# Transformer trunk: gated recurrence, windowed attention, feed-forward and per-layer embedding gates

A Trainium2 kernel in raw Bass, and a series of changes to it. Each change is traced through the code, then its result is given.

SP streams weights into `w_raw`; ACT rounds each tile into `w_hi`, DVE forms the remainder `w_lo`, and PE multiplies in three passes per k, into `bank` 0 to 3 in `pair`. In the first layer a loop over heads 1 to 7 lets PE project head i while it runs the recurrence of head i - 1 in banks 4 to 7, one `recur` step after each k, with ACT, DVE and Pool evaluating gates, decays, masks and the normalised readout. Finished heads land in `mid_hi` and `mid_lo`, and `mid_ready` lets the output projection of round `R_WO` start on them. The second layer runs windowed attention over 16 query heads as a software pipeline over n, with `scores` and `stat` double-buffered. All ordering between engines comes from counted semaphores such as `unit_done`, `k_r`, `g_r`, `pta_r` and `pv_done`.

## The inputs

The reference program's inputs, by name, type and shape:

~~~text
x: float32 [1, 512, 1024]
p: float32 [2, 1, 512, 256]
a_w_in: float32 [1, 1024, 4096]
a_lower_bound: float32 [2, 1024]
a_norm_gain: float32 [1, 128]
a_w_out: float32 [1, 1024, 1024]
kv_w: float32 [1024, 512]
kv_b: float32 [512]
b_w_q: float32 [1, 1024, 1024]
b_b_q: float32 [1, 1024]
b_sinks: float32 [1, 16]
b_w_out: float32 [1, 1024, 1024]
b_b_out: float32 [1, 1024]
ffn_w_gate_up: float32 [2, 1024, 5632]
ffn_w_down: float32 [2, 2816, 1024]
ple_w_up: float32 [2, 256, 1024]
ple_w_gate: float32 [2, 1024, 1024]
ple_b_gate: float32 [2, 1024]
ln_gain: float32 [2, 3, 1024]
ln_bias: float32 [2, 3, 1024]
~~~

## The kernel

This version passes the check below. Parts that the changes do not touch are left out, as marked.

~~~python
from contextlib import ExitStack
import concourse.bass as bass
from concourse import mybir
F32 = mybir.dt.float32
F32R = mybir.dt.float32r
BF16 = mybir.dt.bfloat16
U16 = mybir.dt.uint16
ALU = mybir.AluOpType
ACT = mybir.ActivationFunctionType
AX_X = mybir.AxisListType.X
P = 128
def yoco_trunk(nc, x_in, p_in, a_w_in, a_lb, a_gain, a_w_out, kv_w, kv_b, w_q, b_q, sinks, w_o, b_o,
               w_gu, w_dn, w_up, w_gate, b_gate, ln_g, ln_b, out):
    S, D = x_in.shape[1:]
    NT = D // P
    TT = S // P
    HEADS = NT
    KVD = kv_w.shape[1] // 2
    KVH, HD = 4, 64
    G = D // HD // KVH
    QH = KVH * G
    WIN = P
    F = w_dn.shape[1]
    PT = w_up.shape[1] // P
    LAYERS = w_gu.shape[0]
    ALPHA = (2.0 * LAYERS) ** 0.25
    QSCALE = float(P) ** -0.5
    ASCALE = float(HD) ** -0.5
    LEVELS = P.bit_length() - 1
    FT = F // P
    PARTS = [8, 8, FT - 16]
    KMAX = NT + PT
    HALF = S // 2
    FAR = 1e30
    assert S == 512 and TT == 4 and NT == 8 and PARTS[2] % 2 == 0
    SPLIT_AT = {0: 1, 2: 2, 6: 3, 10: 4}
    RESULT = [(2 * hf + t, side) for hf in range(2) for side in range(2) for t in range(2)]
    R_HG = 0
    R_WO = R_HG + HEADS
    at = R_WO + NT // 4
    R_GU, R_DN, R_PLE = [], [], []
    for layer in range(LAYERS):
        if layer == 1:
            R_KV = at
            R_Q = R_KV + 1
            R_AO = R_Q + 2
# ... lines 47 to 55 left out
    ROUNDS = at
    M_HG, M_GU, M_AT = 0, [[8, 16, 24], [38, 46, 54]], 30
    with ExitStack() as ctx:
        def sb(name, shape, dt=F32):
            return ctx.enter_context(nc.sbuf_tensor(name, shape, dt))
        def sem(name):
            return ctx.enter_context(nc.semaphore(name))
        bank = ctx.enter_context(nc.psum_tensor("bank", [P, 8, S], F32))
# ... lines 64 to 83 left out
        def carve(words):
            taken[0] += words
            assert taken[0] <= 12288
            return arena[:, taken[0] - words:taken[0]]
# ... lines 88 to 101 left out
        v_all = carve(TT * KVD).rearrange("p (b v) -> p b v", b=TT)
        dist = carve(TT * 2 * WIN)
        shared = taken[0]
        scores = [carve(TT * 2 * WIN).rearrange("p (b s) -> p b s", b=TT) for _ in range(2)]
        p_t = carve(TT * 2 * WIN).rearrange("p (b h t) -> p b h t", b=TT, h=2)
        q_s = [carve(S) for _ in range(2)]
        v_cols = p_t[:, :, :, :].rearrange("p b h t -> p (b h t)").rearrange("p (u t) -> p u t", u=2)
        taken[0] = shared
        sq = [carve(S) for _ in range(2)]
        act_t = [carve(S) for _ in range(2)]
        hid = [carve(S) for _ in range(2)]
        sum_y, sum_sq, mean, mean_sq, var, rstd = (carve(S) for _ in range(6))
        out_rows = arena[:, 0:TT * D].rearrange("p (t d) -> p t d", t=TT)
        C_G, C_B = 0, LAYERS * 3 * NT
        C_KV = 2 * LAYERS * 3 * NT
        C_BQ = C_KV + 2 * KVD // P
        C_BO = C_BQ + NT
        N_A = C_BO + NT
        C_PG = N_A
        C_LB = C_PG + LAYERS * NT
        C_NG = C_LB + 2 * NT
        N_ALL = C_NG + 1
        w_landed = [sem(f"w_landed{s}") for s in range(4)]
        up_landed = [sem(f"up_landed{s}") for s in range(4)]
        w_hi_ready, w_lo_ready = sem("w_hi_ready"), sem("w_lo_ready")
# ... lines 127 to 162 left out
        def freed(r):
            return r - (HEADS - 1)
        def x_before(n):
            return NT + 2 * NT * n
        def half(hf):
            return slice(hf * HALF, (hf + 1) * HALF)
        def f32(ap):
            return ap.bitcast(F32)
        def second(ap, l):
            return ap.rearrange("p (b two r) -> p b two r", two=2, r=1 << l)[:, :, 1, :]
        def first(ap, l):
            return ap.rearrange("p (b two r) -> p b two r", two=2, r=1 << l)[:, :, 0, :]
        def totals(l, which):
            t = tot[l].rearrange("p (b two) -> p b two", two=2)[:, :, which:which + 1]
            return t.to_broadcast([P, S >> (l + 1), 1 << l])
        @block.sync
        def _(sp):
# ... lines 180 to 190 left out
            sp.dma_start(vec_rows[C_LB - N_A:C_NG - N_A, 1, :], a_lb.rearrange("l (t p) -> (l t) p", p=P)
                         ).then_inc(vecs_landed, 16)
            sp.dma_start(vec_rows[C_NG - N_A:N_ALL - N_A, 1, :], a_gain).then_inc(vecs_landed, 16)
            sp.dma_start(x_rows, x_in.rearrange("b (t p) d -> p (b t) d", p=P)).then_inc(rows_landed, 16)
            def load(r, par, u, src, kt):
# ... lines 196 to 200 left out
            def tile_of(w, n, k0, kt):
                return w[k0 * P:(k0 + kt) * P, bass.ds(n, P)].rearrange("(k p) n -> p k n", p=P)
            def square(r, w):
                for i in range(2):
                    for s in range(4):
                        load(r + i, s // 2, s % 2, tile_of(w, (4 * i + s) * P, 0, NT), NT)
            def head_units(h):
                for s in range(4):
                    load(h, s // 2, s % 2, tile_of(a_w_in[0], s * D + h * P, 0, NT), NT)
            head_units(0)
            sp.dma_start(p_rows[:, :, :], p_in[0].rearrange("b (t p) d -> p (b t) d", p=P)).then_inc(p_landed[0], 16)
            sp.dma_start(sink[:, :], sinks[0:1, :].to_broadcast([P, QH])).then_inc(sink_landed, 16)
            with sp.Fori(1, HEADS) as h:
                head_units(h)
# ... lines 215 to 248 left out
        def _(pool):
# ... lines 250 to 266 left out
            for l in range(LEVELS):
                pool.affine_select(out=lvl_m[l], in_=lvl_m[l], compare_op=ALU.is_ge, fill=0.0,
                                   base=(1 << l) - 1, pattern=[[0, TT], [2 << l, 64 >> l], [0, 1 << l]],
                                   channel_multiplier=-1).then_inc(masks, 1)
            def head(h):
                pool.wait_ge(k_r, h + 1)
                if not isinstance(h, int):
                    pool.wait_ge(pe_kt, h)
                    pool.wait_ge(st_r, 3 * h)
                for l in range(LEVELS):
                    if l == 0:
                        pool.wait_ge(f_r, h + 1)
                    else:
                        pool.wait_ge(tot_r, LEVELS * h + l)
                    pair = tot[l].rearrange("p (b two) -> p b two", two=2)
                    pool.tensor_tensor(tot[l + 1], pair[:, :, 0], pair[:, :, 1], ALU.mult).then_inc(tot_r, 1)
                    if l == 0:
                        pool.tensor_copy(k_dec, k_raw).then_inc(kd0_r, 1)
# ... lines 285 to 293 left out
            for n in range(3 * LAYERS):
                centre(n)
                if n == 0:
# ... lines 297 to 299 left out
                    pool.iota(dist, pattern=[[0, TT], [-1, 2 * WIN]], base=WIN, channel_multiplier=1,
                              allow_small_or_imprecise_dtypes=True).then_inc(far_ready, 1)
                    pool.wait_ge(far_ready, 2)
                    pool.affine_select(out=dist, in_=dist, compare_op=ALU.is_ge, fill=FAR, base=WIN,
# ... lines 304 to 312 left out
        def _(act):
            def split_hi(r, par, kt):
                for u in range(2):
                    s = 2 * par + u
                    act.wait_ge(w_landed[s], 16 * (r + 1))
                    if kt > NT:
                        layer = R_PLE.index(r if r in R_PLE else r - 1)
                        act.wait_ge(up_landed[s], 16 * (2 * layer + r - R_PLE[layer] + 1))
                    if not (isinstance(r, int) and r == 0):
                        act.wait_ge(unit_done, 4 * r + 2 * par - 2)
                    act.activation(w_hi[:, s, 0:kt * P], w_raw[:, s, 0:kt * P], ACT.Copy).then_inc(w_hi_ready, 1)
            split_hi(0, 0, NT)
            act.wait_ge(lb_ready, 1)
            act.activation(lbs[:, 0, :], lbs[:, 2, :], ACT.Sigmoid).then_inc(lb_ready, 1)
            for k in range(NT):
                act.wait_ge(x_f32, k + 1)
                act.activation(x_hi[:, k, :], x[:, k, :], ACT.Copy).then_inc(x_hi_ready, 1)
            def embedding_hi(layer):
                for k in range(PT):
                    act.wait_ge(turned, 1 + NT + PT * layer + k + 1)
                    act.activation(pe_hi[:, k, :], bank[:, 4 + k, :], ACT.Copy).then_inc(p_hi_ready, 1)
            embedding_hi(0)
            def project(i):
                act.wait_ge(unit_done, 4 * i + 2)
                act.activation(s_q, bank[:, 0, :], ACT.Sigmoid).then_inc(sq_r, 1)
                act.activation(s_f, bank[:, 1, :], ACT.Sigmoid).then_inc(sf_r, 1)
                act.activation(s_n, bank[:, 1, :], ACT.Sigmoid, scale=-1.0).then_inc(sn_r, 1)
            def project_vg(i):
                act.wait_ge(unit_done, 4 * i + 4)
                act.activation(v_t, bank[:, 2, :], ACT.Copy).then_inc(vt_r, 1)
                act.activation(s_g, bank[:, 3, :], ACT.Sigmoid).then_inc(sg_r, 1)
            def keys(h):
                act.wait_ge(pe_kt, h + 1)
                act.activation(kd_row[:, :, :], bank[:, 6, 0:3 * P].rearrange("p (c k) -> p c k", c=3), ACT.Copy
                               ).then_inc(kt_r, 1)
            def readout(h):
                act.wait_ge(pe_o, h + 1)
                act.activation(o_sq, bank[:, 6, :], ACT.Square).then_inc(osq_r, 1)
                act.activation(o_row, bank[:, 6, :], ACT.Copy).then_inc(orow_r, 1)
                act.wait_ge(pe_ms, h + 1)
                act.activation(o_rms, bank[:, 7, :], ACT.Sqrt, bias=eps_rms).then_inc(rms_r, 1)
            def mixed(h):
                act.wait_ge(og_r, h + 1)
                act.activation(mid_hi[:, bass.ds(h, 1), :].rearrange("p a s -> p (a s)"), o_g, ACT.Copy
                               ).then_inc(oh_r, 1)
            eps_rms = vec[:, N_ALL:N_ALL + 1]
            split_hi(0, 1, NT)
            split_hi(1, 0, NT)
            project(0)
            project_vg(0)
            with act.Fori(1, HEADS) as i:
                split_hi(i, 1, NT)
                split_hi(i + 1, 0, NT)
                act.wait_ge(q_r, i)
                act.wait_ge(k_r, i)
                project(i)
                keys(i - 1)
                readout(i - 1)
                act.wait_ge(pe_vtr, i)
                act.wait_ge(g_r, i)
                project_vg(i)
                mixed(i - 1)
            split_hi(R_WO, 1, NT)
            keys(HEADS - 1)
            readout(HEADS - 1)
            mixed(HEADS - 1)
            def squares(n, r, par):
                pp = 2 * r + par
                if pp == NT // 2 - 1:
                    act.activation(vec[0:1, N_ALL + 1 + n:N_ALL + 2 + n], eps_rms[0:1, :], ACT.Sqrt)
                for u in range(2 if pp < NT // 2 - 1 else 1):
                    j = 2 * pp + u
                    act.wait_ge(y_r, (NT + 1) * n + j + 1)
                    if pp == 1:
                        act.wait_ge(sumsq_r, 6 * n + 1)
                    elif pp > 1:
                        act.wait_ge(sumsq_r, 6 * n + 2 * pp - 2 + u)
                    act.activation(sq[u], x[:, j, :], ACT.Square).then_inc(sq_done, 1)
            def norm(n, take_half=None):
# ... lines 392 to 398 left out
                def deviation(hf):
                    act.wait_ge(mean_r, 2 * n + hf + 1)
                    act.activation(mean_sq[:, half(hf)], mean[:, half(hf)], ACT.Square).then_inc(msq_r, 1)
                    act.wait_ge(var_r, 4 * n + 2 * hf + 2)
                    act.activation(rstd[:, half(hf)], var[:, half(hf)], ACT.Sqrt).then_inc(std_r, 1)
                def apply(hf, ks):
                    for k in ks:
                        c = NT * n + k
# ... lines 407 to 430 left out
            def hidden(layer, part, i, par):
# ... lines 432 to 436 left out
                act.activation(mid_hi[:, bass.ds(2 * i + par, 1), :].rearrange("p a s -> p (a s)"), hid[par],
                               ACT.Copy).then_inc(hhi_r[layer], 1)
            def last_tile(to, hf, r, n, func, bias):
                if hf == 0:
# ... lines 441 to 458 left out
            for layer in range(LAYERS):
                if layer == 1:
# ... lines 461 to 463 left out
                    for u in range(2):
                        for side in range(2):
                            at_ = slice(HD * side, HD * side + HD)
                            ins = act.activation(k_pad[at_, 2 * u + side, WIN:], bank[at_, u, :], ACT.Identity,
                                                 bias=vec[at_, C_KV + u:C_KV + u + 1])
                            ins.then_inc(bank_free[0] if u and side else k_w, 1)
                    split_hi(R_Q, 0, NT)
                    act.wait_ge(unit_done, 4 * R_KV + 4)
                    for u in range(2):
                        act.activation(v_cols[:, u, :], bank[:, 2 + u, :], ACT.Identity,
                                       bias=vec[:, C_KV + 2 + u:C_KV + 3 + u]
                                       ).then_inc(bank_free[1] if u else v_w, 1)
                    for n in range(QH + 3):
                        if n in SPLIT_AT:
                            g = SPLIT_AT[n]
                            split_hi(R_Q + g // 2, g % 2, NT)
                        if 2 <= n < QH + 2:
                            act.wait_ge(t_done, n - 1)
                            if n > 2:
                                act.wait_ge(pv_done, n - 2)
                            act.activation(p_t[:, 0:2, :, :].rearrange("p b h t -> p (b h t)"), bank[:, 4, :],
                                           ACT.Copy).then_inc(pta_r, 1)
                        if n < QH:
                            b = n % 2
                            act.wait_ge(nmx_r, n + 1)
                            act.activation(stat[:, b, 3, :], stat[:, b, 1, :], ACT.Exp, bias=sink[:, n:n + 1])
                            for blk in range(TT):
                                ins = act.activation(scores[b][:, blk, :], scores[b][:, blk, :], ACT.Exp,
                                                     bias=stat[:, b, 1, blk:blk + 1],
                                                     accum_out=stat[:, b, 2, blk:blk + 1])
                            ins.then_inc(exp_r, 1)
                        if n >= 3 and (n - 3) % 2 == 1:
                            t = (n - 3) // 2
                            act.wait_ge(pv_done, 2 * t + 2)
                            act.activation(mid_hi[:, t, :], bank[:, 6, :], ACT.Copy).then_inc(ohi_r, 1)
                    def project_out(i, par):
                        r = R_AO + i
                        for u in range(2):
# ... lines 502 to 507 left out
                            act.activation(act_t[u], bank[:, 2 * par + u, :], ACT.Identity,
                                           bias=vec[:, C_BO + j:C_BO + j + 1]).then_inc(biased, 1)
                        squares(3, i, par)
                    def project_last(hf):
                        if hf == 0:
                            act.wait_ge(y_r, (NT + 1) * 3 + NT - 2)
                        last_tile(act_t[1], hf, R_AO + 1, 3, ACT.Identity, vec[:, C_BO + NT - 1:C_BO + NT]
                                  ).then_inc(biased, 1)
# ... lines 516 to 520 left out
                    def gate_up(i, next_kt):
                        split_hi(r + i, 1, NT)
                        hidden(layer, part, i, 0)
                        split_hi(r + i + 1, 0, next_kt)
                        hidden(layer, part, i, 1)
# ... lines 526 to 532 left out
                def embed(i, par):
                    gate(layer, i, par)
                    squares(3 * layer + 2, i, par)
                def gate_last(hf):
                    c = C_PG + NT * layer + NT - 1
                    last_tile(act_t[1], hf, R_PLE[layer] + 1, 3 * layer + 2, ACT.Sigmoid, vec[:, c:c + 1]
                              ).then_inc(gate_r, 1)
# ... lines 540 to 542 left out
        def _(dve):
            def split_lo(r, par, kt):
                for u in range(2):
                    s = 2 * par + u
                    dve.wait_ge(w_hi_ready, 4 * r + s + 1)
                    dve.tensor_tensor(w_lo[:, s, 0:kt * P], w_raw[:, s, 0:kt * P], f32(w_hi[:, s, 0:kt * P]),
                                      ALU.subtract).then_inc(w_lo_ready, 1)
            dve.memset(vec[:, N_ALL:N_ALL + 1], 1e-6)
            dve.wait_ge(turned, 1)
            dve.tensor_copy(vec[:, 0:N_A], bank[:, 4, 0:N_A])
            dve.tensor_copy(vec[:, N_A:N_ALL], bank[:, 4, P:P + N_ALL - N_A]).then_inc(turn_read, 1)
            dve.wait_ge(turn_read, 1)
            dve.tensor_tensor(lbs[:, 2, :], vec[:, C_LB:C_LB + NT], vec[:, C_LB + NT:C_LB + 2 * NT], ALU.subtract
                              ).then_inc(lb_ready, 1)
            for k in range(NT):
                dve.wait_ge(turned, 2 + k)
                dve.tensor_copy(x[:, k, :], bank[:, 4 + (k + 1) % 4, :]).then_inc(x_f32, 1)
                dve.wait_ge(x_hi_ready, k + 1)
                dve.tensor_tensor(x_lo[:, k, :], x[:, k, :], f32(x_hi[:, k, :]), ALU.subtract).then_inc(x_ready, 1)
            split_lo(0, 0, NT)
            dve.wait_ge(lb_ready, 2)
            dve.tensor_scalar(lbs[:, 1, :], lbs[:, 0, :], -1.0, 1.0, ALU.mult, ALU.add).then_inc(lb_ready, 1)
            def embedding_lo(layer):
                for k in range(PT):
                    dve.wait_ge(p_hi_ready, PT * layer + k + 1)
                    dve.tensor_tensor(pe_lo[:, k, :], bank[:, 4 + k, :], f32(pe_hi[:, k, :]), ALU.subtract
                                      ).then_inc(p_lo_ready, 1)
# ... lines 570 to 572 left out
            def project(i):
                dve.wait_ge(sq_r, i + 1)
                dve.scalar_tensor_tensor(q_t, bank[:, 0, :], QSCALE, s_q, ALU.mult, ALU.mult).then_inc(q_r, 1)
                dve.wait_ge(sf_r, i + 1)
                dve.tensor_scalar(f_t, s_f, lbs[:, 1, bass.ds(i, 1)], lbs[:, 0, bass.ds(i, 1)], ALU.mult, ALU.add
                                  ).then_inc(f_r, 1)
                dve.wait_ge(sn_r, i + 1)
                dve.tensor_scalar(k_raw, s_n, lbs[:, 1, bass.ds(i, 1)], None, ALU.mult).then_inc(k_r, 1)
            def gate_of(i):
                dve.wait_ge(sg_r, i + 1)
                dve.tensor_tensor(g_t, bank[:, 3, :], s_g, ALU.mult).then_inc(g_r, 1)
            def query(i):
                dve.wait_ge(q_r, i + 1)
                dve.wait_ge(f_r, i + 1)
                dve.tensor_tensor(q_dec, q_t, f_t, ALU.mult).then_inc(qd_r, 1)
            def scores_of(h):
                dve.wait_ge(pe_diag, h + 1)
                dve.tensor_copy(v_row[:, :, :].rearrange("p c v -> p (c v)"), bank[:, 6, :]).then_inc(vrow_r, 1)
                dve.copy_predicated(a_mat, eye_m.bitcast(U16), bank[:, 7, :]).then_inc(a_r, 1)
                dve.wait_ge(kd0_r, h + 1)
                for l in range(LEVELS):
                    dve.wait_ge(pe_lvl, LEVELS * h + l + 1)
                    dve.wait_ge(a_r, (LEVELS + 1) * h + l + 2)
                    if l:
                        dve.wait_ge(tot_r, LEVELS * h + l)
                        dve.wait_ge(kd_r, LEVELS * h + l)
                    dve.wait_ge(qd_r, (LEVELS + 1) * h + l + 1)
                    dve.tensor_tensor(second(q_dec, l), second(q_dec, l), totals(l, 0), ALU.mult).then_inc(qd_r, 1)
                    dve.tensor_tensor(first(k_dec, l), first(k_dec, l), totals(l, 1), ALU.mult).then_inc(kd_r, 1)
                    shape = "p (b r) -> p b r"
                    dve.copy_predicated(second(a_mat, l), lvl_m[l].bitcast(U16).rearrange(shape, r=1 << l),
                                        bank[:, 4 + l % 2, 0:S // 2].rearrange(shape, r=1 << l)).then_inc(a_r, 1)
            def states(h):
                dve.wait_ge(pe_ds, h + 1)
                dve.wait_ge(tot_r, LEVELS * h + LEVELS)
                term = bank[:, 7, 0:3 * P].rearrange("p (c v) -> p c v", c=3)
                dve.tensor_copy(state[:, 0, :], term[:, 0, :]).then_inc(st_r, 1)
                for c in (1, 2):
                    dve.wait_ge(st_r, 3 * h + c)
                    dve.scalar_tensor_tensor(state[:, c, :], state[:, c - 1, :], tot[LEVELS][:, c:c + 1],
                                             term[:, c, :], ALU.mult, ALU.add).then_inc(st_r, 1)
            def readout(h):
                dve.wait_ge(rms_r, h + 1)
                dve.reciprocal(o_inv, o_rms).then_inc(oinv_r, 1)
                dve.wait_ge(oinv_r, h + 1)
                dve.tensor_tensor(o_n, o_row, o_inv, ALU.mult).then_inc(on_r, 1)
                dve.wait_ge(on_r, h + 1)
                dve.scalar_tensor_tensor(o_g, o_n, vec[:, C_NG:C_NG + 1], g_t, ALU.mult, ALU.mult
                                         ).then_inc(og_r, 1)
                dve.wait_ge(oh_r, h + 1)
                at_ = bass.ds(h, 1)
                dve.tensor_tensor(mid_lo[:, at_, :].rearrange("p a s -> p (a s)"), o_g,
                                  f32(mid_hi[:, at_, :]).rearrange("p a s -> p (a s)"), ALU.subtract
                                  ).then_inc(mid_ready, 1)
            split_lo(0, 1, NT)
            dve.wait_ge(masks, 2 + 3 * LEVELS)
            split_lo(1, 0, NT)
            project(0)
            query(0)
            gate_of(0)
            with dve.Fori(1, HEADS) as i:
                split_lo(i, 1, NT)
                scores_of(i - 1)
                split_lo(i + 1, 0, NT)
                dve.wait_ge(pe_diag, i)
                project(i)
                states(i - 1)
                dve.wait_ge(pe_o, i)
                query(i)
                readout(i - 1)
                gate_of(i)
            dve.wait_ge(k_r, HEADS)
            dve.engine_nop().then_inc(bank_free[0], 1)
            dve.wait_ge(g_r, HEADS)
            dve.engine_nop().then_inc(bank_free[1], 1)
            split_lo(R_WO, 1, NT)
            scores_of(HEADS - 1)
            states(HEADS - 1)
            readout(HEADS - 1)
            def sums(n, i, par):
                pp = 2 * i + par
                j = 2 * pp
                us = range(2 if pp < NT // 2 - 1 else 1)
                dve.wait_ge(y_r, (NT + 1) * n + j + len(us))
                if pp == 0:
                    dve.tensor_tensor(sum_y, x[:, 0, :], x[:, 1, :], ALU.add).then_inc(sumy_r, 1)
                    dve.wait_ge(sq_done, (NT + 1) * n + 2)
                    dve.tensor_tensor(sum_sq, sq[0], sq[1], ALU.add).then_inc(sumsq_r, 1)
                else:
                    for u in us:
                        dve.wait_ge(sumy_r, 6 * n + 2 * pp - 1 + u)
                        dve.tensor_tensor(sum_y, sum_y, x[:, j + u, :], ALU.add).then_inc(sumy_r, 1)
                    for u in us:
                        dve.wait_ge(sq_done, (NT + 1) * n + j + u + 1)
                        dve.wait_ge(sumsq_r, 6 * n + 2 * pp - 1 + u)
                        dve.tensor_tensor(sum_sq, sum_sq, sq[u], ALU.add).then_inc(sumsq_r, 1)
            def free_bank(par):
                dve.engine_nop().then_inc(bank_free[par], 1)
            def norm(n, take_half):
# ... lines 672 to 680 left out
                def invert(hf):
                    dve.wait_ge(std_r, 2 * n + hf + 1)
                    dve.reciprocal(rstd[:, half(hf)], rstd[:, half(hf)]).then_inc(rstd_r, 1)
                    dve.wait_ge(rstd_r, 2 * n + hf + 1)
                def low(hf, k):
                    if n < 3 * LAYERS - 1:
                        dve.wait_ge(x_hi_ready, x_before(n) + NT * hf + k + 1)
                        dve.tensor_tensor(x_lo[:, k, half(hf)], x[:, k, half(hf)], f32(x_hi[:, k, half(hf)]),
                                          ALU.subtract).then_inc(x_ready, 1)
                def scale(hf, k):
                    dve.wait_ge(cen_r, 2 * NT * n + NT * hf + k + 1)
                    dve.tensor_tensor(x[:, k, half(hf)], x[:, k, half(hf)], rstd[:, half(hf)], ALU.mult
                                      ).then_inc(nrm_r, 1)
# ... lines 694 to 739 left out
            def add_half(n, r, scale):
                def take(hf):
# ... lines 742 to 746 left out
                    dve.scalar_tensor_tensor(at_, at_, scale, bank[:, 3 if hf == 0 else 0, 0:HALF],
                                             ALU.mult, ALU.add).then_inc(y_r, 1)
                return take
            def hidden(layer, part, i, par):
# ... lines 751 to 757 left out
                dve.tensor_tensor(mid_lo[:, at_, :].rearrange("p a s -> p (a s)"), hid[par],
                                  f32(mid_hi[:, at_, :]).rearrange("p a s -> p (a s)"), ALU.subtract
                                  ).then_inc(mid_ready, 1)
            rounds(R_WO, 2, NT, NT, add_to_stream(0, R_WO, ALPHA, True), begun=True)
            norm(0, add_half(0, R_WO + 1, ALPHA))
            for layer in range(LAYERS):
                if layer == 1:
# ... lines 765 to 777 left out
                    dve.wait_ge(sink_landed, 16)
                    def query_tile(j):
                        dve.wait_ge(unit_done, 4 * R_Q + j + 1)
                        dve.tensor_scalar(q_s[j % 2], bank[:, 7, :], vec[:, C_BQ + j:C_BQ + j + 1], ASCALE,
                                          ALU.add, ALU.mult).then_inc(q_ok, 1)
                        if j % 2:
                            free_bank(j // 2 % 2)
                    query_tile(0)
                    for n in range(QH + 3):
# ... lines 787 to 789 left out
                        if n < QH:
                            slope = 2.0 ** (-8.0 * (n + 1) / QH)
                            dve.wait_ge(s_done, n + 1)
                            if n >= 2:
                                dve.wait_ge(t_done, n - 1)
                            dve.scalar_tensor_tensor(scores[b].rearrange("p b s -> p (b s)"), dist, -slope,
                                                     bank[:, 2 * b:2 * b + 2, :].rearrange("p a s -> p (a s)"),
                                                     ALU.mult, ALU.add).then_inc(sc_r, 1)
                            dve.wait_ge(sc_r, n + 1)
                            dve.tensor_reduce(stat[:, b, 0, :], scores[b], AX_X, ALU.max).then_inc(mx_r, 1)
                            dve.wait_ge(mx_r, n + 1)
                            dve.tensor_scalar(stat[:, b, 1, :], stat[:, b, 0, :], sink[:, n:n + 1], -1.0,
                                              ALU.max, ALU.mult).then_inc(nmx_r, 1)
                        if 2 <= n < QH + 2:
                            dve.wait_ge(t_done, n - 1)
                            if n > 2:
                                dve.wait_ge(pv_done, n - 2)
                            dve.tensor_copy(p_t[:, 2:4, :, :].rearrange("p b h t -> p (b h t)"), bank[:, 5, :]
                                            ).then_inc(ptb_r, 1)
                        if 1 <= n <= QH:
# ... lines 810 to 813 left out
                            dve.wait_ge(den_r, m + 1)
                            dve.reciprocal(stat[:, c, 4, :], stat[:, c, 3, :]).then_inc(rden_r, 1)
                            dve.wait_ge(rden_r, m + 1)
                            for blk in range(TT):
# ... lines 818 to 820 left out
                        if n >= 3 and (n - 3) % 2 == 1:
                            t = (n - 3) // 2
                            dve.wait_ge(ohi_r, t + 1)
                            dve.tensor_tensor(mid_lo[:, t, :], bank[:, 6, :], f32(mid_hi[:, t, :]),
                                              ALU.subtract).then_inc(mid_ready, 1)
                        if n % 2 == 0 and n // 2 + 1 < NT:
                            query_tile(n // 2 + 1)
# ... lines 828 to 848 left out
                    def gate_up(i, next_kt):
                        split_lo(r + i, 1, NT)
                        hidden(layer, part, i, 0)
                        split_lo(r + i + 1, 0, next_kt)
                        hidden(layer, part, i, 1)
# ... lines 854 to 880 left out
                def embed_last(hf):
                    dve.wait_ge(gate_r, (NT + 1) * layer + NT + hf)
                    dve.tensor_tensor(hid[1][:, half(hf)], bank[:, 5 if hf == 0 else 1, 0:HALF],
                                      act_t[1][:, half(hf)], ALU.mult).then_inc(up_r, 1)
                    dve.wait_ge(up_r, 3 * layer + 2 + hf)
                    at_ = x[:, NT - 1, half(hf)]
# ... lines 887 to 895 left out
        def _(pe):
            def product(to, s, k, hi, lo, start, stop):
                cols = slice(k * P, (k + 1) * P)
                pe.matmul(to, w_hi[:, s, cols], hi, start=start, stop=False)
                pe.matmul(to, w_hi[:, s, cols], lo, start=False, stop=False)
                return pe.matmul(to, w_lo[:, s, cols], hi, start=False, stop=stop)
            def free(r, par, taken=None):
                if taken is not None:
                    pe.wait_ge(taken, r)
                elif not isinstance(r, int) or r > 0:
                    pe.wait_ge(bank_free[par], freed(r))
            def pair(r, par, kt, hi, lo, ready, base, also=None, taken=None, ks=None):
                for k in range(kt) if ks is None else ks:
                    if k == 0:
                        free(r, par, taken)
                    if ready is not None:
                        pe.wait_ge(ready, base + k + 1)
                    for u in range(2):
                        s = 2 * par + u
                        if k == 0:
                            pe.wait_ge(w_lo_ready, 4 * r + s + 1)
                        ins = product(bank[:, s, :], s, k, hi[:, k, :], lo[:, k, :], k == 0, k == kt - 1)
                        if k == kt - 1:
                            ins.then_inc(unit_done, 1)
                    if also is not None:
                        also(k)
# ... lines 922 to 933 left out
            def up_product(to, s, cols):
                for k in range(PT):
                    ins = product(to, s, NT + k, pe_hi[:, k, cols], pe_lo[:, k, cols], k == 0, k == PT - 1)
                return ins
# ... lines 938 to 1001 left out
            pe.wait_ge(p_lo_ready, PT)
            def recur(h, step):
                if step == 1:
                    pe.wait_ge(vt_r, h + 1)
                    for c in range(TT):
                        ins = pe.transpose(bank[:, 6, c * P:(c + 1) * P], v_t[:, c * P:(c + 1) * P], ident[:, :])
                    ins.then_inc(pe_vtr, 1)
                    pe.wait_ge(k_r, h + 1)
                    pe.wait_ge(q_r, h + 1)
                    for c in range(TT):
                        at_ = slice(c * P, (c + 1) * P)
                        ins = pe.matmul(bank[:, 7, at_], k_raw[:, at_], q_t[:, at_], start=True, stop=True)
                    ins.then_inc(pe_diag, 1)
                elif 2 <= step <= LEVELS + 1:
                    l = step - 2
                    pe.wait_ge(qd_r, (LEVELS + 1) * h + l + 1)
                    if l == 0:
                        pe.wait_ge(kd0_r, h + 1)
                    else:
                        pe.wait_ge(kd_r, LEVELS * h + l)
                    pe.wait_ge(a_r, (LEVELS + 1) * h + (l + 1 if l >= 2 else 1))
                    for c in range(TT):
                        at_ = slice(c * P, (c + 1) * P)
                        ins = pe.matmul(bank[:, 4 + l % 2, c * 64:(c + 1) * 64].rearrange(
                            "p (b r) -> p b r", r=1 << l), k_dec[:, at_], second(q_dec[:, at_], l),
                            start=True, stop=True)
                    ins.then_inc(pe_lvl, 1)
                elif step == LEVELS + 2:
                    pe.wait_ge(kd_r, LEVELS * h + LEVELS)
                    pe.wait_ge(vrow_r, h + 1)
                    for c in range(3):
                        ins = pe.transpose(bank[:, 6, c * P:(c + 1) * P], k_dec[:, c * P:(c + 1) * P], ident[:, :])
                    ins.then_inc(pe_kt, 1)
                elif step == LEVELS + 4:
                    pe.wait_ge(kt_r, h + 1)
                    pe.wait_ge(a_r, (LEVELS + 1) * h + 2)
                    for c in range(3):
                        ins = pe.matmul(bank[:, 7, c * P:(c + 1) * P], kd_row[:, c, :], v_row[:, c, :],
                                        start=True, stop=True)
                    ins.then_inc(pe_ds, 1)
                elif step == LEVELS + 6:
                    pe.wait_ge(a_r, (LEVELS + 1) * (h + 1) + 1)
                    pe.wait_ge(qd_r, (LEVELS + 1) * (h + 1))
                    pe.wait_ge(st_r, 3 * h + 3)
                    for c in range(TT):
                        at_ = slice(c * P, (c + 1) * P)
                        ins = pe.matmul(bank[:, 6, at_], v_row[:, c, :], a_mat[:, at_], start=True, stop=c == 0)
                        if c:
                            ins = pe.matmul(bank[:, 6, at_], state[:, c - 1, :], q_dec[:, at_],
                                            start=False, stop=True)
                    ins.then_inc(pe_o, 1)
                elif step == LEVELS + 7:
                    pe.wait_ge(osq_r, h + 1)
                    pe.matmul(bank[:, 7, :], ones_v[:, :], o_sq, start=True, stop=True).then_inc(pe_ms, 1)
            pair(0, 0, NT, x_hi, x_lo, x_ready, 0)
            pair(0, 1, NT, x_hi, x_lo, x_ready, 0)
            with pe.Fori(1, HEADS) as i:
                h = i - 1
                pair(i, 0, NT, x_hi, x_lo, None, 0, lambda k: recur(h, k), k_r)
                pair(i, 1, NT, x_hi, x_lo, None, 0, lambda k: recur(h, NT + k), g_r)
            last = HEADS - 1
            pair(R_WO, 0, NT, mid_hi, mid_lo, mid_ready, M_HG, lambda k: recur(last, k), ks=range(last))
            pair(R_WO, 1, NT, mid_hi, mid_lo, mid_ready, M_HG, lambda k: recur(last, last + k), ks=range(last))
            recur(last, 2 * last)
            pair(R_WO, 0, NT, mid_hi, mid_lo, mid_ready, M_HG, ks=[last])
            pair(R_WO, 1, NT, mid_hi, mid_lo, mid_ready, M_HG, ks=[last])
            def rounds(r0, n, kt, hi, lo, ready, base):
                if n:
                    with pe.Fori(r0, r0 + n) as r:
                        pair(r, 0, kt, hi, lo, ready, base)
                        pair(r, 1, kt, hi, lo, ready, base)
            pair(R_WO + 1, 0, NT, mid_hi, mid_lo, None, 0)
            closing(R_WO + 1, NT, mid_hi, mid_lo, None, 0, 0)
            for layer in range(LAYERS):
                if layer == 1:
# ... lines 1077 to 1085 left out
                    ins.then_inc(v_turn, 1)
                    def query_tile(j, ks):
                        for k in ks:
                            if k == 0:
                                pe.wait_ge(w_lo_ready, 4 * R_Q + j + 1)
                                if j:
                                    pe.wait_ge(q_ok, j)
                            ins = product(bank[:, 7, :], j % 4, k, x_hi[:, k, :], x_lo[:, k, :],
                                          k == 0, k == NT - 1)
                        if NT - 1 in ks:
                            ins.then_inc(unit_done, 1)
                    def scores_of(n):
                        b, g = n % 2, n // G
                        rows = slice(HD * (n % 2), HD * (n % 2) + HD)
                        pe.wait_ge(q_ok, n // 2 + 1)
                        if n == 0:
                            pe.wait_ge(k_ok, KVH)
                        if n >= 2:
                            pe.wait_ge(sc_r, n - 1)
                        for blk in range(TT):
                            ins = pe.matmul(bank[:, 2 * b + blk // 2, (blk % 2) * 2 * WIN:(blk % 2 + 1) * 2 * WIN],
                                            q_s[n // 2 % 2][rows, blk * P:(blk + 1) * P],
                                            k_pad[rows, g, blk * WIN:(blk + 2) * WIN], start=True, stop=True)
                        ins.then_inc(s_done, 1)
# ... lines 1110 to 1113 left out
                    for n in range(QH + 2):
                        if n + 1 < QH:
                            scores_of(n + 1)
                        if 1 <= n <= QH:
# ... lines 1118 to 1120 left out
                                pe.wait_ge(v_ok, 2)
                            else:
                                pe.wait_ge(pta_r, m)
                                pe.wait_ge(ptb_r, m)
                            for blk in range(TT):
                                for side in range(2):
                                    at_ = (blk % 2) * 2 * P + side * P
                                    ins = pe.transpose(bank[:, 4 + blk // 2, at_:at_ + P],
                                                       scores[c][:, blk, side * P:(side + 1) * P], ident[:, :])
                            ins.then_inc(t_done, 1)
                        j = (n + 3) // 2
                        if j < NT:
                            query_tile(j, range(NT // 2) if n % 2 else range(NT // 2, NT))
                        if 2 <= n:
                            m = n - 2
                            kvh, t = m // G, m // 2
                            rows = slice(HD * (m % 2), HD * (m % 2) + HD)
                            vs = slice(HD * kvh, HD * kvh + HD)
                            pe.wait_ge(pta_r, m + 1)
                            pe.wait_ge(ptb_r, m + 1)
                            if t >= 1:
                                pe.wait_ge(mid_ready, M_AT + t)
                            for blk in range(TT):
                                to = bank[rows, 6, blk * P:(blk + 1) * P]
                                if blk:
                                    pe.matmul(to, v_all[:, blk - 1, vs], p_t[:, blk, 0, :], start=True, stop=False)
                                ins = pe.matmul(to, v_all[:, blk, vs], p_t[:, blk, 1, :], start=blk == 0, stop=True)
                            ins.then_inc(pv_done, 1)
                    turn_embedding(1)
                    rounds(R_AO, 1, NT, mid_hi, mid_lo, mid_ready, M_AT)
# ... lines 1151 to 1166 left out
                for pp in range(NT // 2 - 1):
# ... lines 1168 to 1179 left out
                    for u in range(2):
                        up_product(bank[:, 4 + u, :], 2 * par + u, slice(0, S)).then_inc(unit_done, 1)
                closing(R_PLE[layer] + 1, NT, x_hi, x_lo, None, 0, n, up=True)
            for hf in range(2):
# ... lines 1184 to 1190 left out
_INS = ['x', 'p', 'a_w_in', 'a_lower_bound', 'a_norm_gain', 'a_w_out', 'kv_w', 'kv_b', 'b_w_q', 'b_b_q', 'b_sinks',
        'b_w_out', 'b_b_out', 'ffn_w_gate_up', 'ffn_w_down', 'ple_w_up', 'ple_w_gate', 'ple_b_gate', 'ln_gain',
        'ln_bias']
def kernel(**inputs):
# ... lines 1195 to 1200 left out
    for name in _INS:
        a = _np.ascontiguousarray(inputs[name])
        arrays[f"in_{name}_dram"] = a
        args.append(nc.dram_tensor(f"in_{name}_dram", a.shape, _mybir.dt.from_np(a.dtype), kind="ExternalInput").ap())
    shape = inputs['x'].shape
    args.append(nc.dram_tensor("out_0_dram", shape, _mybir.dt.float32, kind="ExternalOutput").ap())
# ... lines 1207 to 1210 left out
~~~

## The check

Each version is built for the chip and then run in the instruction-level simulator with its race detector on. The run must end, and the outputs must be finite and agree with the reference within bounds. A version can fail by a data race (a PSUM bank conflict among them), a semaphore race, a deadlock, NaN or inf, wrong values, a read of memory that it has not written, or a refusal by the build. The simulator fills memory that was never written with NaN and refuses most reads of bytes that still belong to an earlier tile.

## Change 1, to the kernel above

~~~diff
--- before.py
+++ after.py
@@ -360,8 +360,10 @@
             split_hi(1, 0, NT)
             project(0)
             project_vg(0)
-            with act.Fori(1, HEADS) as i:
+            def head(i):
                 split_hi(i, 1, NT)
+                if not (isinstance(i, int) and i == 1):
+                    mixed(i - 2)
                 split_hi(i + 1, 0, NT)
                 act.wait_ge(q_r, i)
                 act.wait_ge(k_r, i)
@@ -371,8 +373,11 @@
                 act.wait_ge(pe_vtr, i)
                 act.wait_ge(g_r, i)
                 project_vg(i)
-                mixed(i - 1)
+            head(1)
+            with act.Fori(2, HEADS) as i:
+                head(i)
             split_hi(R_WO, 1, NT)
+            mixed(HEADS - 2)
             keys(HEADS - 1)
             readout(HEADS - 1)
             mixed(HEADS - 1)
@@ -585,7 +590,7 @@
                 dve.wait_ge(q_r, i + 1)
                 dve.wait_ge(f_r, i + 1)
                 dve.tensor_tensor(q_dec, q_t, f_t, ALU.mult).then_inc(qd_r, 1)
-            def scores_of(h):
+            def scores_of(h, read_before):
                 dve.wait_ge(pe_diag, h + 1)
                 dve.tensor_copy(v_row[:, :, :].rearrange("p c v -> p (c v)"), bank[:, 6, :]).then_inc(vrow_r, 1)
                 dve.copy_predicated(a_mat, eye_m.bitcast(U16), bank[:, 7, :]).then_inc(a_r, 1)
@@ -602,6 +607,10 @@
                     shape = "p (b r) -> p b r"
                     dve.copy_predicated(second(a_mat, l), lvl_m[l].bitcast(U16).rearrange(shape, r=1 << l),
                                         bank[:, 4 + l % 2, 0:S // 2].rearrange(shape, r=1 << l)).then_inc(a_r, 1)
+                    if read_before:
+                        readout(h - 1, l)
+                    if l == 0:
+                        gate_of(h)
             def states(h):
                 dve.wait_ge(pe_ds, h + 1)
                 dve.wait_ge(tot_r, LEVELS * h + LEVELS)
@@ -611,44 +620,54 @@
                     dve.wait_ge(st_r, 3 * h + c)
                     dve.scalar_tensor_tensor(state[:, c, :], state[:, c - 1, :], tot[LEVELS][:, c:c + 1],
                                              term[:, c, :], ALU.mult, ALU.add).then_inc(st_r, 1)
-            def readout(h):
-                dve.wait_ge(rms_r, h + 1)
-                dve.reciprocal(o_inv, o_rms).then_inc(oinv_r, 1)
-                dve.wait_ge(oinv_r, h + 1)
-                dve.tensor_tensor(o_n, o_row, o_inv, ALU.mult).then_inc(on_r, 1)
-                dve.wait_ge(on_r, h + 1)
-                dve.scalar_tensor_tensor(o_g, o_n, vec[:, C_NG:C_NG + 1], g_t, ALU.mult, ALU.mult
-                                         ).then_inc(og_r, 1)
-                dve.wait_ge(oh_r, h + 1)
-                at_ = bass.ds(h, 1)
-                dve.tensor_tensor(mid_lo[:, at_, :].rearrange("p a s -> p (a s)"), o_g,
-                                  f32(mid_hi[:, at_, :]).rearrange("p a s -> p (a s)"), ALU.subtract
-                                  ).then_inc(mid_ready, 1)
+            def gated(h):
+                dve.wait_ge(orow_r, h + 1)
+                dve.wait_ge(g_r, h + 1)
+                dve.scalar_tensor_tensor(o_n, o_row, vec[:, C_NG:C_NG + 1], g_t, ALU.mult, ALU.mult
+                                         ).then_inc(on_r, 1)
+            def readout(h, piece):
+                if piece < 4:
+                    if piece == 0:
+                        dve.wait_ge(rms_r, h + 1)
+                    at_ = slice(piece * P, (piece + 1) * P)
+                    dve.reciprocal(o_inv[:, at_], o_rms[:, at_]).then_inc(oinv_r, 1)
+                elif piece == 5:
+                    dve.wait_ge(oinv_r, 4 * h + 4)
+                    dve.wait_ge(on_r, h + 1)
+                    dve.tensor_tensor(o_g, o_n, o_inv, ALU.mult).then_inc(og_r, 1)
+                elif piece == 6:
+                    dve.wait_ge(oh_r, h + 1)
+                    at_ = bass.ds(h, 1)
+                    dve.tensor_tensor(mid_lo[:, at_, :].rearrange("p a s -> p (a s)"), o_g,
+                                      f32(mid_hi[:, at_, :]).rearrange("p a s -> p (a s)"), ALU.subtract
+                                      ).then_inc(mid_ready, 1)
             split_lo(0, 1, NT)
             dve.wait_ge(masks, 2 + 3 * LEVELS)
             split_lo(1, 0, NT)
             project(0)
             query(0)
-            gate_of(0)
-            with dve.Fori(1, HEADS) as i:
+            def head(i):
                 split_lo(i, 1, NT)
-                scores_of(i - 1)
+                scores_of(i - 1, not (isinstance(i, int) and i == 1))
                 split_lo(i + 1, 0, NT)
-                dve.wait_ge(pe_diag, i)
                 project(i)
                 states(i - 1)
                 dve.wait_ge(pe_o, i)
                 query(i)
-                readout(i - 1)
-                gate_of(i)
+                gated(i - 1)
+            head(1)
+            with dve.Fori(2, HEADS) as i:
+                head(i)
             dve.wait_ge(k_r, HEADS)
             dve.engine_nop().then_inc(bank_free[0], 1)
+            split_lo(R_WO, 1, NT)
+            scores_of(HEADS - 1, True)
             dve.wait_ge(g_r, HEADS)
             dve.engine_nop().then_inc(bank_free[1], 1)
-            split_lo(R_WO, 1, NT)
-            scores_of(HEADS - 1)
             states(HEADS - 1)
-            readout(HEADS - 1)
+            gated(HEADS - 1)
+            for piece in range(LEVELS):
+                readout(HEADS - 1, piece)
             def sums(n, i, par):
                 pp = 2 * i + par
                 j = 2 * pp
@@ -1060,8 +1079,11 @@
                 pair(i, 0, NT, x_hi, x_lo, None, 0, lambda k: recur(h, k), k_r)
                 pair(i, 1, NT, x_hi, x_lo, None, 0, lambda k: recur(h, NT + k), g_r)
             last = HEADS - 1
-            pair(R_WO, 0, NT, mid_hi, mid_lo, mid_ready, M_HG, lambda k: recur(last, k), ks=range(last))
-            pair(R_WO, 1, NT, mid_hi, mid_lo, mid_ready, M_HG, lambda k: recur(last, last + k), ks=range(last))
+            steps = [(0, range(last - 1), 0), (1, range(last - 1), last - 1), (0, [last - 1], last - 1),
+                     (1, [last - 1], last)]
+            for par, ks, first_step in steps:
+                pair(R_WO, par, NT, mid_hi, mid_lo, mid_ready, M_HG, lambda k: recur(last, first_step + k),
+                     (k_r, g_r)[par], ks)
             recur(last, 2 * last)
             pair(R_WO, 0, NT, mid_hi, mid_lo, mid_ready, M_HG, ks=[last])
             pair(R_WO, 1, NT, mid_hi, mid_lo, mid_ready, M_HG, ks=[last])
~~~

The change spreads the `readout` of heads 0 to 6 over the next head's `scores_of`, moves `gate_of` there, delays `mixed` by one head, and regroups PE's closing `recur` steps. Two things are to be checked: whether the waits on `og_r`, `oh_r`, `mid_ready` and `g_r` can all be met in the new order, and whether `o_rms`, `o_row` and `g_t` are overwritten only after their last read.

In round i, `mixed(i - 2)` waits for `og_r` at i - 1, which DVE raises in piece 5, after level 5 of `scores_of`. PE feeds levels 0 to 5 with steps 2 to 7, inside `pair(i, 0, ...)`. Level 6 is step 8, behind the wait for `g_r` at i, and `gate_of(i - 1)` has run after level 0. Piece 6 then gets `oh_r` from `mixed(i - 2)`. In the tail `last` is 7 and the steps run 0-5, 6-11, 12, 13, 14. `g_r` 8 is wanted after step 5; `mid_ready` 7 is wanted only at k = 6, after step 8. Every wait is met.

Piece 5 waits for `oinv_r` at `4 * h + 4` and `on_r` at h + 1, so the reads of `o_rms` and `o_row` are over when `og_r` rises. ACT's `readout(h + 1)` stands behind `mixed(h)`, which waits for that count.

`g_t` is rewritten by `gate_of(h + 1)`, behind level 0's `a_r` wait. That count includes the `eye_m` copy queued after `gated(h)` on DVE, whose queue the Trainium skill (PSUM — Partial Sum Buffer) calls strict FIFO.

Verdict: it passes the check.

Result: the version passed the check.

## Change 2, on top of change 1

~~~diff
--- before.py
+++ after.py
@@ -626,10 +626,10 @@
                 dve.scalar_tensor_tensor(o_n, o_row, vec[:, C_NG:C_NG + 1], g_t, ALU.mult, ALU.mult
                                          ).then_inc(on_r, 1)
             def readout(h, piece):
-                if piece < 4:
-                    if piece == 0:
+                if 1 <= piece <= 4:
+                    if piece == 1:
                         dve.wait_ge(rms_r, h + 1)
-                    at_ = slice(piece * P, (piece + 1) * P)
+                    at_ = slice((piece - 1) * P, piece * P)
                     dve.reciprocal(o_inv[:, at_], o_rms[:, at_]).then_inc(oinv_r, 1)
                 elif piece == 5:
                     dve.wait_ge(oinv_r, 4 * h + 4)
~~~

The change moves the four column pieces of the reciprocal in `readout` from pieces 0–3 to pieces 1–4, leaving piece 0 empty. Two things are to be checked: whether pieces 1–4 cover every column of `o_inv` and bring `oinv_r` to `4 * h + 4` before piece 5, and whether `o_rms` keeps its head's values until piece 4 has read it.

`LEVELS` is 7, so `scores_of` and the tail loop over `range(LEVELS)` both pass pieces 0 to 6. Piece 0 now matches no branch. Pieces 1 to 4 take `slice((piece - 1) * P, piece * P)`, which is columns 0 to 511 of S = 512, with one `oinv_r` increment each. After head h the count is `4 * h + 4`, exactly what piece 5 waits for, and all four stand in front of piece 5 on DVE. The wait on `rms_r` moves to piece 1 together with the first slice, so no slice is read before ACT's Sqrt is done.

ACT overwrites `o_rms` in `readout(h + 1)`. On ACT that call stands behind `mixed(h)`: in round h + 2, or in the tail as `mixed(HEADS - 2)` before `readout(HEADS - 1)`. `mixed(h)` waits for `og_r` at h + 1, which DVE raises only in piece 5, after the fourth reciprocal has been counted. Piece 4 has therefore read its columns.

`o_inv` is kept the same length of time it is needed: the next head's piece 1 follows piece 6's wait on `oh_r`, which ACT raises only after piece 5's `og_r`.

Verdict: it passes the check.

Result: the version passed the check.

## Change 3, on top of change 2

~~~diff
--- before.py
+++ after.py
@@ -478,14 +478,18 @@
                         act.activation(v_cols[:, u, :], bank[:, 2 + u, :], ACT.Identity,
                                        bias=vec[:, C_KV + 2 + u:C_KV + 3 + u]
                                        ).then_inc(bank_free[1] if u else v_w, 1)
-                    for n in range(QH + 3):
+                    for n in range(QH + 4):
                         if n in SPLIT_AT:
                             g = SPLIT_AT[n]
                             split_hi(R_Q + g // 2, g % 2, NT)
-                        if 2 <= n < QH + 2:
-                            act.wait_ge(t_done, n - 1)
-                            if n > 2:
-                                act.wait_ge(pv_done, n - 2)
+                        if n >= 5 and n % 2:
+                            t = (n - 5) // 2
+                            act.wait_ge(pv_done, 2 * t + 2)
+                            act.activation(mid_hi[:, t, :], bank[:, 6, :], ACT.Copy).then_inc(ohi_r, 1)
+                        if 3 <= n < QH + 3:
+                            act.wait_ge(t_done, n - 2)
+                            if n > 3:
+                                act.wait_ge(pv_done, n - 3)
                             act.activation(p_t[:, 0:2, :, :].rearrange("p b h t -> p (b h t)"), bank[:, 4, :],
                                            ACT.Copy).then_inc(pta_r, 1)
                         if n < QH:
~~~

The change delays ACT's copy into `p_t` by one iteration, extends its loop to `QH + 4`, and inserts a `mid_hi` copy at odd `n`. Two things are to be checked: whether ACT's waits on `t_done`, `pv_done` and `nmx_r` can be met in the new order, and whether each `t` writes `mid_hi` and raises `ohi_r` exactly once, as DVE's waits assume.

`QH` is 16. The `p_t` copy of head m now stands at n = m + 3 and waits for `t_done` m + 1 and `pv_done` m. It precedes the Exp block, so `pta_r` reaches n - 2 before ACT waits for `nmx_r` n + 1. DVE's score step for that count wants `t_done` n - 1, whose transposes need `pta_r` n - 2. No circle closes here.

The old block, `if n >= 3 and (n - 3) % 2 == 1:`, is still present and runs at n = 4, 6, ..., 18 with t = 0 to 7. The new block runs at n = 5, 7, ..., 19, also with t = 0 to 7. At n = 4 ACT copies `p_t`, making `pta_r` 2, issues five Exp activations and writes `mid_hi[:, 0, :]`. At n = 5 it writes that slice again behind `pv_done` 2. That count needed `pta_r` 2, so it covers ACT only through the `p_t` copy, and ACT does not wait for `ohi_r` between the two writes. No wait orders the second write behind the first: a data race.

`ohi_r` also rises twice per t, so DVE's wait for t = 1 passes early. That needs the n = 5 write first.

Verdict: it fails with a data race.

Result: the version failed with a data race.

~~~text
RaceCondition: Single-core race (core 0)
WRITE(mid_hi) without proper synchronization with prior op WRITE(mid_hi) which is Activation instruction #442, but this WRITE is only synchronized with Activation instructions through #436.
Prior Instruction I-1714 : ACT Activation wait:S[pv_done]>=2 out=[dt.float32r@mid_hi_set:[[4096, 128], [1, 512]]] in=[dt.float32@bank_set+3072:[[4096, 128], [1, 512]], 0, 1, 0] func=ActivationFunctionType.Copy  update:S[att_hi]++1
Current Instruction I-1716 : ACT Activation wait:S[pv_done]>=2 out=[dt.float32r@mid_hi_set:[[4096, 128], [1, 512]]] in=[dt.float32@bank_set+3072:[[4096, 128], [1, 512]], 0, 1, 0] func=ActivationFunctionType.Copy  update:S[att_hi]++1
~~~

## Change 4, to the kernel above

~~~diff
--- before.py
+++ after.py
@@ -1060,8 +1060,11 @@
                 pair(i, 0, NT, x_hi, x_lo, None, 0, lambda k: recur(h, k), k_r)
                 pair(i, 1, NT, x_hi, x_lo, None, 0, lambda k: recur(h, NT + k), g_r)
             last = HEADS - 1
-            pair(R_WO, 0, NT, mid_hi, mid_lo, mid_ready, M_HG, lambda k: recur(last, k), ks=range(last))
-            pair(R_WO, 1, NT, mid_hi, mid_lo, mid_ready, M_HG, lambda k: recur(last, last + k), ks=range(last))
+            steps = [(0, range(last - 1), 0), (1, range(last - 1), last - 1), (0, [last - 1], last - 1),
+                     (1, [last - 1], last)]
+            for par, ks, first_step in steps:
+                pair(R_WO, par, NT, mid_hi, mid_lo, mid_ready, M_HG, lambda k: recur(last, first_step + k),
+                     (k_r, g_r)[par], ks)
             recur(last, 2 * last)
             pair(R_WO, 0, NT, mid_hi, mid_lo, mid_ready, M_HG, ks=[last])
             pair(R_WO, 1, NT, mid_hi, mid_lo, mid_ready, M_HG, ks=[last])
~~~

The change regroups PE's closing `pair` calls for `R_WO`, redistributes the last head's `recur` steps among them, and passes `k_r` or `g_r` as `taken`. Two things are to be checked: whether `k_r` and `g_r` reaching `R_WO` show that banks 0–3 have been read, and whether the `recur` steps run once each in order, with every `mid_ready` wait reachable.

`R_WO` equals `HEADS`, 8, so `free` now waits for `k_r` 8 and `g_r` 8. The eighth `k_r` is `k_raw` in `project(7)`. DVE has by then waited for `sq_r`, `sf_r` and `sn_r` at 8, so ACT's reads of banks 0 and 1 are over, and `q_t`, DVE's read of bank 0, stands ahead of `k_raw` in a queue that the Trainium skill (PSUM — Partial Sum Buffer) calls strict FIFO. The eighth `g_r` is `gate_of(7)` itself reading bank 3, after `sg_r` 8. ACT's read of bank 2 raises `vt_r` 8, and PE waits for that in step 1, before the first product into bank 2. Banks 0 to 3 have been read.

`last` is 7. The four groups run steps 0-5, 6-11, 6 + 6 = 12 and 7 + 6 = 13, and `recur(last, 2 * last)` is 14. Each lambda is called inside its own `pair`, so it sees its own `first_step`.

k = 6 wants `mid_ready` 7, which DVE's `readout(6)` raises inside the head loop. Only k = 7 wants `readout(7)`, and it follows all fifteen steps. `split_lo(R_WO, 1, NT)` precedes `scores_of(HEADS - 1)`, so the second group's weights arrive without needing any of these steps.

Verdict: it passes the check.

Result: the version passed the check.
